# A change to a kernel

A Trainium2 kernel in Tile. Each change is traced through the code before it is run; then its result is given, and at the end why.

## The inputs

From the reference program:

~~~python
D_MODEL = 2048
BATCH = 1
SEQ = 256
DEPTH = 1
GRID_W = 64
CTX_LEN = 256
EPS = 1e-6
ATT_HEADS = 16
ATT_KV_HEADS = 4
ATT_GROUP = ATT_HEADS // ATT_KV_HEADS
ATT_HEAD_DIM = 128
ATT_WIDTH = ATT_HEADS * ATT_HEAD_DIM
ATT_KV_WIDTH = ATT_KV_HEADS * ATT_HEAD_DIM
WINDOW = 128
Q_BLOCK = 128
ROPE_BASE = 10000.0
HG_HEADS = 16
HG_EXPAND = 128
HG_HEAD_V = 128
HG_FDIM = HG_HEADS * HG_EXPAND
HG_VDIM = HG_HEADS * HG_HEAD_V
CHUNK = 64
LB_REST_INIT = 1.5
N_BRANCH = 2
OFF_ATT_Q = 0
OFF_ATT_K = OFF_ATT_Q + ATT_WIDTH
OFF_ATT_V = OFF_ATT_K + ATT_KV_WIDTH
OFF_ATT_G = OFF_ATT_V + ATT_KV_WIDTH
OFF_HG_Q = OFF_ATT_G + ATT_WIDTH
OFF_HG_FF = OFF_HG_Q + HG_FDIM
OFF_HG_FB = OFF_HG_FF + HG_FDIM
OFF_HG_I = OFF_HG_FB + HG_FDIM
OFF_HG_G = OFF_HG_I + HG_VDIM
OFF_MERGE = OFF_HG_G + HG_VDIM
IN_COLS = OFF_MERGE + N_BRANCH * D_MODEL
kernel_name = 'hybrid_hgrn2_swa_sink_block'
_drawn_inputs = setup_inputs
def setup_inputs(seed: int = 0) -> dict:
    key = jax.random.key(seed)
    ks = jax.random.split(key, 17)
    f32 = jnp.float32
    nrm = lambda k, shape: jax.random.normal(k, shape, dtype=f32)
    return {
        'x': nrm(ks[0], (BATCH, SEQ, D_MODEL)),
        'c': nrm(ks[1], (BATCH, D_MODEL)),
        'ctx': nrm(ks[2], (BATCH, CTX_LEN, D_MODEL)),
        'c_ctx': nrm(ks[3], (D_MODEL,)),
        'w_ada': nrm(ks[4], (DEPTH, D_MODEL, 3 * D_MODEL)) * (0.5 * D_MODEL ** -0.5),
        'b_ada': nrm(ks[5], (DEPTH, 3 * D_MODEL)) * 0.02,
        'norm_gain': 1.0 + 0.02 * nrm(ks[6], (DEPTH, D_MODEL)),
        'w_in': nrm(ks[7], (DEPTH, D_MODEL, IN_COLS)) * D_MODEL ** -0.5,
        'b_merge': nrm(ks[8], (DEPTH, N_BRANCH, D_MODEL)) * 0.02,
        'lb_logits_fwd': (0.1 * nrm(ks[9], (DEPTH + 1, HG_FDIM))).at[-1].add(LB_REST_INIT),
        'lb_logits_bwd': (0.1 * nrm(ks[10], (DEPTH + 1, HG_FDIM))).at[-1].add(LB_REST_INIT),
        'hgrn_norm_gain': 1.0 + 0.02 * nrm(ks[11], (DEPTH, HG_VDIM)),
        'w_o_hgrn': nrm(ks[12], (DEPTH, HG_VDIM, D_MODEL)) * HG_VDIM ** -0.5,
        'sink_logits': nrm(ks[13], (DEPTH, ATT_HEADS)) * 0.5,
        'w_o_attn': nrm(ks[14], (DEPTH, ATT_WIDTH, D_MODEL)) * ATT_WIDTH ** -0.5,
        'w_out': nrm(ks[15], (DEPTH, D_MODEL, D_MODEL)) * D_MODEL ** -0.5,
        'final_norm_gain': 1.0 + 0.02 * nrm(ks[16], (D_MODEL,)),
    }
def setup_inputs(seed=0):
    import zlib
    import numpy as np
    out = dict(_drawn_inputs(seed))
    spreads = {}
    factors = {'ctx': 6.502,
     'c_ctx': 3.121,
     'b_ada': 5.965,
     'norm_gain': 8.0,
     'b_merge': 21.596,
     'lb_logits_fwd': 2.936,
     'lb_logits_bwd': 2.984,
     'hgrn_norm_gain': 39.943,
     'sink_logits': 8.0,
     'final_norm_gain': 8.418}
    for name, (base, spread) in spreads.items():
        noise = np.random.default_rng([zlib.crc32(name.encode()), seed]).standard_normal(out[name].shape)
        drawn = base * np.exp(spread * noise) if base else spread * noise
        out[name] = jnp.asarray(drawn.astype(out[name].dtype))
    for name, factor in factors.items():
        out[name] = (out[name] * factor).astype(out[name].dtype)
    return out
~~~

## The kernel

This version passes the check below.

~~~python
from contextlib import ExitStack
import concourse.bass as bass
import concourse.tile as tile
from concourse import mybir
from concourse._compat import with_exitstack
F32 = mybir.dt.float32
F32R = mybir.dt.float32r
U8 = mybir.dt.uint8
AF = mybir.ActivationFunctionType
ALU = mybir.AluOpType
PSUM = bass.MemoryType.PSUM
P = 128
D = 2048
T = 256
KT = D // P
HD = 128
EPS = 1e-6
NEG = -3.0e38
PRIO = 100000
C_Q, C_K, C_V, C_G = 0, 2048, 2560, 3072
C_HQ, C_FF, C_FB, C_HI, C_HG = 5120, 7168, 9216, 11264, 13312
C_MA, C_MB = 15360, 17408
K_ID = 0
K_COS = 128
K_SIN = K_COS + 2 * HD
K_TRI = K_SIN + 2 * HD
K_END = K_TRI + 2 * P
LEVELS = (1, 2, 4, 8, 16, 32, 64)
@with_exitstack
def block_kernel(ctx: ExitStack, tc: tile.TileContext, x, c, cx, c_ctx, w_ada, b_ada, norm_gain, w_in,
                 b_merge, lb_f, lb_b, hg_gain, w_oh, sink, w_oa, w_out, fin_gain, cst, msk, out):
    nc = tc.nc
    pe, act, dve, pool = nc.tensor, nc.scalar, nc.vector, nc.gpsimd
    def pl(name, bufs=1, **kw):
        return tc.tile_pool(name=name, bufs=bufs, **kw)
    base = ctx.enter_context(pl("base"))
    wp = ctx.enter_context(pl("wp"))
    pj = ctx.enter_context(pl("pj", 4, space=PSUM))
    ps = ctx.enter_context(pl("ps", 1, space=PSUM))
    def row_bcast(src, n):
        return bass.AP(src.tensor, src.offset, [[0, P], [1, n]])
    def wload(w, row0, nk, col0, ncol, rp=None):
        raw = (rp or wp).tile([P, 1024], F32, tag="raw", name="raw", bufs=4)
        rv = raw[:, : len(col0) * nk * ncol].rearrange("p (g k c) -> p g k c", g=len(col0), k=nk)
        for g, co in enumerate(col0):
            nc.sync.dma_start(rv[:, g], w[row0: row0 + nk * P, co: co + ncol].rearrange("(k p) c -> p k c", p=P))
        return raw, rv
    def wchunk(w, row0, nk, col0, ncol):
        cl = col0 if isinstance(col0, tuple) else (col0,)
        raw, rv = wload(w, row0, nk, cl, ncol)
        h = wp.tile([P, 1024], F32R, tag="wh", name="wh", bufs=3)
        lo = wp.tile([P, 1024], F32R, tag="wl", name="wl", bufs=3)
        n = len(cl) * nk * ncol
        with tc.high_priority(PRIO):
            act.activation(h[:, :n], raw[:, :n], AF.Copy)
            dve.tensor_tensor(lo[:, :n], raw[:, :n], h[:, :n].bitcast(F32), op=ALU.subtract)
        parts = [(h[:, g * nk * ncol: (g + 1) * nk * ncol].rearrange("p (k c) -> p k c", k=nk),
                  lo[:, g * nk * ncol: (g + 1) * nk * ncol].rearrange("p (k c) -> p k c", k=nk)) for g in range(len(cl))]
        return parts if isinstance(col0, tuple) else parts[0]
    def mm3(o, s, m, first, last):
        pe.matmul(o, s[0], m[0], start=first, stop=False)
        pe.matmul(o, s[0], m[1], start=False, stop=False)
        pe.matmul(o, s[1], m[0], start=False, stop=last)
    def bank(name="pj"):
        return pj.tile([P, 512], F32, tag="pj", name=name)
    def proj_tok_g(w, col0, src, toks, also=None):
        banks = [bank() for _ in toks]
        for k0 in range(0, KT, 2):
            h, lo = wchunk(w, k0 * P, 2, col0, 512)
            for i, t in enumerate(toks):
                for j in range(2):
                    mm3(banks[i], src(k0 + j, t), (h[:, j, :], lo[:, j, :]), k0 + j == 0, k0 + j == KT - 1)
            if also:
                also(k0)
            yield
        return banks
    def proj_tok(*a):
        g = proj_tok_g(*a)
        while True:
            try:
                next(g)
            except StopIteration as e:
                return e.value
    def proj_col_chunk(banks, ch, k0, ntok, nk=4, j0=0):
        h, lo = ch
        for i in range(2):
            cs = slice(i * P, (i + 1) * P)
            for j in range(j0, j0 + nk):
                kt = k0 + j
                mm3(banks[i][:, :ntok], (h[:, j, cs], lo[:, j, cs]), (xH[:, kt, :ntok], xL[:, kt, :ntok]),
                    kt == 0, kt == KT - 1)
    def proj_col(w, col0, ntok):
        banks = [bank() for _ in range(2)]
        for k0 in range(0, KT, 4):
            proj_col_chunk(banks, wchunk(w, k0 * P, 4, col0, 256), k0, ntok)
        return banks
    cs = base.tile([P, K_END], F32, name="cs")
    ident = cs[:, K_ID: K_ID + P]
    mk = base.tile([P, 8, P], U8, name="mk")
    mhalf = base.tile([P, 8], F32, name="mhalf")
    pool.memset(mhalf, -0.5)
    xH = base.tile([P, KT, 512], F32R, tag="xH", name="xH")
    xL = base.tile([P, KT, 512], F32R, tag="xL", name="xL")
    bH = base.tile([P, KT, T], F32R, name="bH")
    bL = base.tile([P, KT, T], F32R, name="bL")
    cols = base.tile([P, P], F32, name="cols")
    lbc = base.tile([P, 4, 16], F32, name="lbc")
    turn = [0]
    def alt():
        turn[0] ^= 1
        return f"al{turn[0] + 1}"
    def rstd_of(ss, n, rs):
        w = ss.shape[1]
        pool.tensor_scalar(rs, ss, 1.0 / n, EPS, op0=ALU.mult, op1=ALU.add)
        pool.tensor_tensor(rs, rs, mhalf[:, :w], op=ALU.pow)
    def x_st(kt, t):
        sl = slice(t * P, (t + 1) * P)
        return xH[:, kt, sl], xL[:, kt, sl]
    def ada_unit(u, rp, cT):
        pa = ps.tile([P, 512], F32, tag="al1", name="pa")
        for k0 in range(0, KT, 4):
            wr = wload(w_ada, k0 * P, 4, (u * 256,), 256, wp if k0 == 8 else rp)[1][:, 0]
            for g in range(4):
                pe.matmul(pa[32 * g: 32 * g + 32, :256], cT[:, k0 + g, :], wr[:, g, :], start=k0 == 0,
                          stop=k0 == KT - 4, tile_position=(0, 32 * g))
        part = rp.tile([P, 256], F32, tag="part", name="part", bufs=2)
        act.activation(part, pa[:, :256], AF.Copy)
        tq = ps.tile([P, 512], F32, tag="tp", name="tq")
        for q in range(2):
            pe.transpose(tq[:, q * P: (q + 1) * P], part[:, q * P: (q + 1) * P], ident)
        red = rp.tile([P, 2, 2], F32, tag="red", name="red", bufs=2)
        dve.tensor_reduce(red, tq[:, :256].rearrange("p (q g r) -> p q r g", q=2, g=4)[:, :, 0:2, :],
                          mybir.AxisListType.X, ALU.add)
        return red
    def gate_chunk(acc, g, k0):
        wr = wload(w_ada, k0 * P, 2, (4096 + 512 * g,), 512)[1][:, 0]
        for j in range(2):
            cc = cg[:, k0 + j: k0 + j + 1]
            if k0 + j == 0:
                dve.tensor_scalar(acc, wr[:, j, :], cc, None, op0=ALU.mult)
            else:
                dve.scalar_tensor_tensor(acc, wr[:, j, :], cc, acc, op0=ALU.mult, op1=ALU.add)
    def gate_end(acc, g):
        tq = ps.tile([P, 512], F32, tag="tp", name="tqg")
        for q in range(4):
            pe.transpose(tq[:, q * P: (q + 1) * P], acc[:, q * P: (q + 1) * P], ident)
        red = base.tile([P, 4], F32, tag="redg", name="redg")
        dve.tensor_reduce(red, tq.rearrange("p (q k) -> p q k", q=4), mybir.AxisListType.X, ALU.add)
        gv = gcol[:, 4 * g: 4 * g + 4]
        dve.tensor_tensor(gv, red, gv, op=ALU.add)
    cg = base.tile([P, KT], F32, name="cg")
    gcol = base.tile([P, KT], F32, name="gcol")
    with pl("st", reuse_waits="tile") as st:
        cT = st.tile([P, KT, 32], F32, name="cT")
        rows = st.tile([P, P], F32, name="rows")
        crow = st.tile([48, P], F32, name="crow")
        rv = lambda a: a.rearrange("(r p) -> r p", p=P)
        with tc.high_priority(3 * PRIO):
            nc.scalar.dma_start(cs[:, :P], cst[:, :P])
            nc.sync.dma_start(crow[0:16, :], c.rearrange("o (r p) -> (o r) p", p=P))
            nc.sync.dma_start(crow[16:32, :], rv(c_ctx))
            nc.sync.dma_start(crow[32:48, :], rv(b_ada[4096:6144]))
            csig = st.tile([32, P], F32, name="csig")
            act.activation(csig, crow[:32], AF.Sigmoid)
            dve.tensor_tensor(crow[:32], csig, crow[:32], op=ALU.mult)
            tp = ps.tile([P, 512], F32, tag="tp", name="tp")
            pe.transpose(tp[:, :48], crow, ident[:48, :48])
            dve.tensor_copy(gcol, tp[:, 32:48])
            dve.tensor_copy(cg, tp[:, 0:16])
            pool.memset(cT, 0.0)
            dve.tensor_copy(cT[:, :, 0:2], tp[:, :32].rearrange("p (i k) -> p k i", i=2))
        xr = [st.tile([P, D], F32, tag=f"xr{i}", name=f"xr{i}") for i in range(4)]
        nc.scalar.dma_start(rows[0:32, :], b_ada[0:4096].rearrange("(r p) -> r p", p=P))
        nc.scalar.dma_start(rows[32:48, :], rv(norm_gain))
        nc.scalar.dma_start(rows[48:80, :], lb_f.rearrange("d (r p) -> (d r) p", p=P))
        nc.scalar.dma_start(rows[80:112, :], lb_b.rearrange("d (r p) -> (d r) p", p=P))
        nc.scalar.dma_start(rows[112:128, :], rv(hg_gain))
        nc.scalar.dma_start(cs[:, P:], cst[:, P:])
        tp = ps.tile([P, 512], F32, tag="tp", name="tp")
        pe.transpose(tp[:, :P], rows, ident)
        dve.tensor_copy(cols, tp[:, :P])
        ssx = st.tile([P, 4], F32, name="ssx")
        ssy = st.tile([P, 4, 4], F32, name="ssy")
        rsx = st.tile([P, 4], F32, name="rsx")
        def load_x():
            for i in range(4):
                with tc.high_priority(2 * PRIO):
                    nc.sync.dma_start(xr[i], (x if i < 2 else cx)[(i % 2) * P: (i % 2 + 1) * P, :])
        def scale_x():
            for i in range(4):
                for n in range(4):
                    sq = base.tile([P, 512], F32, tag="sm", name="sq", bufs=3)
                    act.activation(sq, xr[i][:, n * 512: (n + 1) * 512], AF.Square, accum_out=ssy[:, i, n: n + 1])
                dve.tensor_reduce(ssx[:, i: i + 1], ssy[:, i, :], mybir.AxisListType.X, ALU.add)
                rstd_of(ssx[:, i: i + 1], D, rsx[:, i: i + 1])
                dve.tensor_scalar(xr[i], xr[i], rsx[:, i: i + 1], None, op0=ALU.mult)
        mod = st.tile([P, 2, KT, 2], F32, name="mod")
        def modulation(u, s):
            with tc.high_priority(2 * PRIO):
                modulation_(u, s)
        def modulation_(u, s):
            red = ada_unit(8 * s + u, st, cT)
            bcol = cols[:, 16 * s + 2 * u: 16 * s + 2 * u + 2].unsqueeze(2).to_broadcast([P, 2, 2])
            mv = mod[:, s, 2 * u: 2 * u + 2, :]
            dve.tensor_tensor(mv, red, bcol, op=ALU.add)
            if s == 1:
                dve.tensor_scalar(mv, mv, 1.0, None, op0=ALU.add)
                ngc = cols[:, 32 + 2 * u: 34 + 2 * u].unsqueeze(2).to_broadcast([P, 2, 2])
                dve.tensor_tensor(mv, mv, ngc, op=ALU.mult)
        def bounds():
            l4 = cols[:, 48:112].rearrange("p (d r h) -> p d r h", d=2, r=2)
            lm = st.tile([P, 2, 16], F32, name="lm")
            le = st.tile([P, 2, 2, 16], F32, name="le")
            dve.tensor_tensor(lm, l4[:, :, 0, :], l4[:, :, 1, :], op=ALU.max)
            for r in range(2):
                dve.tensor_tensor(le[:, :, r, :], l4[:, :, r, :], lm, op=ALU.subtract)
            act.activation(le, le, AF.Exp)
            dve.tensor_tensor(lm, le[:, :, 0, :], le[:, :, 1, :], op=ALU.add)
            dve.reciprocal(lm, lm)
            dve.tensor_tensor(lbc[:, 0:2, :], le[:, :, 0, :], lm, op=ALU.mult)
            dve.tensor_scalar(lbc[:, 2:4, :], lbc[:, 0:2, :], -1.0, 1.0, op0=ALU.mult, op1=ALU.add)
            mkf = wp.tile([P, 1024], F32, tag="raw", name="mkf", bufs=4)
            nc.sync.dma_start(mkf, msk)
            dve.tensor_copy(mk.rearrange("p a b -> p (a b)"), mkf)
        modulation(0, 0)
        load_x()
        modulation(0, 1)
        scale_x()
        first = [(bank(), bank()), (bank(), bank()),
                 tuple(ps.tile([P, 512], F32, tag=tg, name="pf") for tg in ("o", "al2"))]
        for u in range(8):
            ch = wchunk(w_in, 2 * u * P, 2, (C_FF, C_FB), 256)
            if u % 2 == 0:
                ch2 = wchunk(w_in, 2 * u * P, 4, C_FF + 256, 256)
            if u < 7:
                for s in range(2):
                    modulation(u + 1, s)
            if u == 1:
                bounds()
            for kt in range(2 * u, 2 * u + 2):
                tk = ps.tile([P, 512], F32, tag="tp", name="tk")
                for i in range(4):
                    pe.transpose(tk[:, i * P: (i + 1) * P], xr[i][:, kt * P: (kt + 1) * P], ident)
                xm = base.tile([P, 512], F32, tag="sm", name="xm", bufs=3)
                for i in range(2):
                    ts_ = slice(i * T, (i + 1) * T)
                    dve.tensor_scalar(xm[:, ts_], tk[:, ts_], mod[:, 1, kt, i: i + 1], mod[:, 0, kt, i: i + 1],
                                      op0=ALU.mult, op1=ALU.add)
                act.activation(xH[:, kt, :], xm, AF.Copy)
                dve.tensor_tensor(xL[:, kt, :], xm, xH[:, kt, :].bitcast(F32), op=ALU.subtract)
            proj_col_chunk(first[0], ch[0], 2 * u, 512, 2)
            proj_col_chunk(first[1], ch[1], 2 * u, 512, 2)
            proj_col_chunk(first[2], ch2, 4 * (u // 2), 512, 2, 2 * (u % 2))
    biases = {}
    def bias_row(row, n):
        bb = base.tile([P, 512], F32, tag="bb", name="bb", bufs=2)
        nc.gpsimd.dma_start(bb, row_bcast(b_merge[row: row + 1, n * 512: (n + 1) * 512], 512))
        return bb
    hp = ctx.enter_context(pl("hg", reuse_waits="tile"))
    zero = hp.tile([P, 1], F32, name="zero")
    pool.memset(zero, 0.0)
    zeros = zero.to_broadcast([P, T])
    def forget(banks, d, h0, F):
        for i in range(2):
            sg = base.tile([P, 512], F32, tag="sm", name="sg", bufs=3)
            act.activation(sg, banks[i], AF.Sigmoid)
            dve.tensor_scalar(F[:, i, :], sg, lbc[:, 2 + d, h0 + i: h0 + i + 1],
                              lbc[:, d, h0 + i: h0 + i + 1], op0=ALU.mult, op1=ALU.add)
    def pair(g, p, v, vc, gate, F, banks_q):
        h0 = 4 * g + 2 * p
        hs = slice(2 * p * HD, (2 * p + 2) * HD)
        A = hp.tile([P, 4, 512], F32, tag="A", name="A")
        X2 = hp.tile([P, 2048], F32, tag="X2", name="X2")
        E = X2[:, :1024].rearrange("p (d h t) -> p d h t", d=2, h=2)
        qk = hp.tile([P, 2, 512], F32, tag="qk", name="qk")
        qT, ksum = qk[:, 0, :], qk[:, 1, :]
        so = hp.tile([P, 2, 512], F32, tag="so", name="so")
        Kmt = hp.tile([P, 2, 512], F32, tag="Km", name="Kmt")
        def v3(ap):
            return ap.rearrange("p (h t) -> p h t", h=2)
        for d in range(2):
            act.activation(v3(A[:, 3 * d, :]), F[d][:, :, 0:T], AF.Identity, scale=-1.0, bias=1.0)
        for i in range(2):
            pool.memset(E[:, 0, i, T - 1: T], 1.0)
            pool.memset(E[:, 1, i, 0:1], 1.0)
            fa = F[0][:, i, T + 1: 512]
            ea = E[:, 0, i, 0: T - 1]
            rev = lambda a: bass.AP(a.tensor, a.offset + T - 2, [list(a.ap[0]), [-1, T - 1]])
            dve.tensor_tensor_scan(rev(ea), rev(fa), zeros[:, : T - 1], 1.0, ALU.mult, ALU.add)
            dve.tensor_tensor_scan(E[:, 1, i, 1:T], F[1][:, i, T: 511], zeros[:, : T - 1], 1.0, ALU.mult, ALU.add)
        for d in range(2):
            dve.scalar_tensor_tensor(E[:, d], F[d][:, :, T:512], -1.0, E[:, d], op0=ALU.add, op1=ALU.mult)
        wT = X2[:, 1024:].rearrange("p (a s) -> p a s", a=8)
        for d in range(2):
            tw = ps.tile([P, 512], F32, tag="tp", name="tw")
            for i in range(2):
                for s in range(2):
                    pe.transpose(tw[:, (2 * i + s) * P: (2 * i + s + 1) * P], E[:, d, i, s * P: (s + 1) * P], ident)
            act.activation(wT[:, 4 * d: 4 * d + 4, :], tw.rearrange("p (a b) -> p a b", a=4), AF.Copy)
        S = so[:, 0, :].rearrange("p (d h v) -> p d h v", d=2, h=2)
        sb = ps.tile([P, 512], F32, tag=alt(), name="sb")
        for d in range(2):
            for i in range(2):
                o = sb[:, (2 * d + i) * HD: (2 * d + i + 1) * HD]
                for s in range(2):
                    pe.matmul(o, wT[:, 4 * d + 2 * i + s, :], vc[:, s, (2 * p + i) * HD: (2 * p + i + 1) * HD],
                              start=s == 0, stop=s == 1)
        act.activation(so[:, 0, :], sb, AF.Copy, scale=-1.0)
        for i in range(2):
            sg = base.tile([P, 512], F32, tag="sm", name="sgq", bufs=3)
            act.activation(sg[:, :T], banks_q[i][:, :T], AF.Sigmoid)
            dve.tensor_tensor(qT[:, i * T: (i + 1) * T], banks_q[i][:, :T], sg[:, :T], op=ALU.mult)
        dve.tensor_tensor(v3(A[:, 2, :]), v3(qT), F[0][:, :, 0:T], op=ALU.mult)
        dve.tensor_tensor(v3(A[:, 1, :]), v3(qT), F[1][:, :, 0:T], op=ALU.mult)
        dve.tensor_tensor(ksum, A[:, 0, :], A[:, 3, :], op=ALU.add)
        AT = X2[:, :1024].rearrange("p (a t) -> p a t", a=8)
        dg = ps.tile([P, 512], F32, tag=alt(), name="dg")
        for a in range(4):
            sl = slice(a * P, (a + 1) * P)
            pe.matmul(dg[:, sl], ksum[:, sl], qT[:, sl], start=True, stop=True)
        act.activation(AT[:, 0:4, :], dg.rearrange("p (a b) -> p a b", a=4), AF.Copy)
        TT = X2[:, 1024:]
        Tcur, toff = None, 0
        Af = A.rearrange("p a t -> p (a t)")
        pst = list(Af.ap[0])
        def mix(a0, da, t0, nt, b):
            return bass.AP(Af.tensor, Af.offset + a0 * 512 + t0,
                           [pst, [2 * b, nt // (2 * b)], [da * 512 + b, 2], [1, b]])
        b = 1
        while b <= 128:
            al = ps.tile([P, 512], F32, tag=alt(), name="al")
            if b < 128:
                Km = Kmt[:, LEVELS.index(b) % 2, :]
                act.activation(Km.rearrange("p (n two b) -> p n two b", two=2, b=b), mix(0, 3, 0, 512, b), AF.Copy)
                for a in range(4):
                    sl = slice(a * P, (a + 1) * P)
                    pe.matmul(al[:, sl].rearrange("p (n two b) -> p n two b", two=2, b=b), Km[:, sl],
                              mix(1, 1, a * P, P, b), start=True, stop=True)
                m = mk[:, LEVELS.index(b), :].unsqueeze(1).to_broadcast([P, 4, P])
                dve.copy_predicated(AT[:, 0:4, :], m, al.rearrange("p (a b) -> p a b", a=4))
            else:
                for i in range(2):
                    t0, t1 = slice(i * T, i * T + P), slice(i * T + P, (i + 1) * T)
                    pe.matmul(al[:, 2 * i * P: (2 * i + 1) * P], A[:, 0, t0], A[:, 2, t1], start=True, stop=True)
                    pe.matmul(al[:, (2 * i + 1) * P: (2 * i + 2) * P], A[:, 3, t1], A[:, 1, t0], start=True, stop=True)
                act.activation(AT[:, 4:8, :], al.rearrange("p (a b) -> p a b", a=4), AF.Copy)
            n2 = 512 // (2 * b)
            if b == 1:
                even = [F[d][:, :, 0:T].rearrange("p h (n two) -> p h n two", two=2)[:, :, :, 0] for d in range(2)]
                odd = [F[d][:, :, 0:T].rearrange("p h (n two) -> p h n two", two=2)[:, :, :, 1] for d in range(2)]
            else:
                tv = Tcur.rearrange("p d (n two) -> p d n two", two=2)
                even, odd = tv[:, :, :, 0], tv[:, :, :, 1]
            Tn = TT[:, toff: toff + 2 * n2].rearrange("p (d n) -> p d n", d=2)
            if b == 1:
                for d in range(2):
                    for a, par, f in ((d, 0, odd[d]), (2 + d, 1, even[d])):
                        av = v3(A[:, a, :]).rearrange("p h (n two) -> p h n two", two=2)[:, :, :, par]
                        dve.tensor_tensor(av, av, f, op=ALU.mult)
                    dve.tensor_tensor(v3(Tn[:, d, :]), even[d], odd[d], op=ALU.mult)
            else:
                for a0, par, f in ((0, 0, odd), (2, 1, even)):
                    av = A[:, a0: a0 + 2, :].rearrange("p a (n two b) -> p a n two b", two=2, b=b)[:, :, :, par, :]
                    if b == 128 and a0 == 0:
                        dve.tensor_tensor(av[:, 1], av[:, 1], f[:, 1].unsqueeze(2).to_broadcast([P, n2, b]),
                                          op=ALU.mult)
                    elif b == 128:
                        dve.tensor_tensor(av[:, 0], av[:, 0], f[:, 0].unsqueeze(2).to_broadcast([P, n2, b]),
                                          op=ALU.mult)
                    else:
                        dve.tensor_tensor(av, av, f.unsqueeze(3).to_broadcast([P, 2, n2, b]), op=ALU.mult)
                if b < 128:
                    dve.tensor_tensor(Tn, even, odd, op=ALU.mult)
            Tcur = Tn
            toff += 2 * n2
            b *= 2
        ob = ps.tile([P, 2, 2, HD], F32, tag="o", name="ob")
        for t in range(2):
            tq = slice(t * P, (t + 1) * P)
            for i in range(2):
                o = ob[:, t, i, :]
                hv = slice((2 * p + i) * HD, (2 * p + i + 1) * HD)
                ht = slice(i * T + t * P, i * T + (t + 1) * P)
                pe.matmul(o, AT[:, 2 * i + t, :], v[:, t, hv], start=True, stop=False)
                pe.matmul(o, AT[:, 4 + 2 * i + (1 - t), :], v[:, 1 - t, hv], start=False, stop=False)
                pe.matmul(o, A[:, 2, ht], S[:, 0, i, :], start=False, stop=False)
                pe.matmul(o, A[:, 1, ht], S[:, 1, i, :], start=False, stop=True)
        srs = hp.tile([P, 8], F32, tag="ss", name="ss", bufs=2)
        ss, rs = srs[:, :4], srs[:, 4:]
        ot = so[:, 1, :].rearrange("p (t h v) -> p t h v", t=2, h=2)
        for t in range(2):
            for i in range(2):
                act.activation(ot[:, t, i, :], ob[:, t, i, :], AF.Square, accum_out=ss[:, 2 * t + i: 2 * t + i + 1])
        rstd_of(ss, HD, rs)
        for t in range(2):
            for i in range(2):
                dve.scalar_tensor_tensor(ot[:, t, i, :], ob[:, t, i, :], rs[:, 2 * t + i: 2 * t + i + 1],
                                         gate[:, t, (2 * p + i) * HD: (2 * p + i + 1) * HD],
                                         op0=ALU.mult, op1=ALU.mult)
        to = ps.tile([P, 2, 2, HD], F32, tag="tp", name="to")
        for i in range(2):
            for t in range(2):
                pe.transpose(to[:, i, t, :], ot[:, t, i, :], ident)
        for i in range(2):
            h = h0 + i
            gc = cols[:, 112 + h: 113 + h]
            tv = to[:, i].rearrange("p t v -> p (t v)")
            act.activation(bH[:, h, :], tv, AF.Copy, scale=gc)
            dve.scalar_tensor_tensor(bL[:, h, :], tv, gc, bH[:, h, :].bitcast(F32), op0=ALU.mult, op1=ALU.subtract)
    for g in range(4):
        for p in range(2):
            h0 = 4 * g + 2 * p
            F = [None if h0 == 2 and d == 0 else
                 hp.tile([P, 2, 512], F32, tag=f"F{d}", name=f"F{d}", bufs=2 - d) for d in range(2)]
            if g == 0 and p == 0:
                F1 = hp.tile([P, 2, 512], F32, tag="F0", name="F1", bufs=2)
                forget(first[0], 0, h0, F[0])
                forget(first[1], 1, h0, F[1])
                forget(first[2], 0, h0 + 2, F1)
            else:
                if h0 == 2:
                    F[0] = F1
                else:
                    forget(proj_col(w_in, C_FF + h0 * HD, 512), 0, h0, F[0])
                forget(proj_col(w_in, C_FB + h0 * HD, 512), 1, h0, F[1])
            if p == 0:
                acc = hp.tile([P, 2, 512], F32, tag="acc", name="acc")[:, 0, :]
                bv = proj_tok(w_in, C_HI + 512 * g, x_st, range(4), lambda k0: gate_chunk(acc, g, k0))
                v = hp.tile([P, 2, 512], F32, tag="v", name="v")
                vc = hp.tile([P, 2, 512], F32, tag="vc", name="vc")
                for t in range(4):
                    act.activation((v if t < 2 else vc)[:, t % 2, :], bv[t], AF.Copy)
                gate_end(acc, g)
                bg = proj_tok(w_in, C_HG + 512 * g, x_st, range(2))
                gate = hp.tile([P, 2, 512], F32, tag="gate", name="gate")
                for t in range(2):
                    sg = base.tile([P, 512], F32, tag="sm", name="sgg", bufs=3)
                    act.activation(sg, bg[t], AF.Sigmoid)
                    dve.tensor_tensor(gate[:, t, :], bg[t], sg, op=ALU.mult)
            banks_q = proj_col(w_in, C_HQ + h0 * HD, T)
            if h0 == 14:
                for n in range(2):
                    biases[0, n] = bias_row(0, n)
            pair(g, p, v, vc, gate, F, banks_q)
    def b_st(kt, t):
        sl = slice(t * P, (t + 1) * P)
        return bH[:, kt, sl], bL[:, kt, sl]
    y = [None] * 4
    def merge_gate(bm, n, row, dst):
        bb = biases.pop((row, n), None)
        if bb is None:
            bb = bias_row(row, n)
        for t in range(2):
            dve.tensor_tensor(dst[:, t, :], bm[t], bb, op=ALU.add)
            act.activation(dst[:, t, :], dst[:, t, :], AF.Sigmoid)
    def part_a(n):
        by = proj_tok(w_oh, n * 512, b_st, range(2))
        for t in range(2):
            dve.tensor_tensor(y[n][:, t, :], by[t], y[n][:, t, :], op=ALU.mult)
    for n in range(4):
        bm = proj_tok(w_in, C_MA + n * 512, x_st, range(2))
        y[n] = (hp.tile([P, 2, 512], F32, tag="F0", name="y", bufs=2) if n < 2 else
                hp.tile([P, 2, 512], F32, tag=("F1", "vc")[n - 2], name="y"))
        merge_gate(bm, n, 0, y[n])
        if n == 2:
            part_a(0)
    for n in range(1, 4):
        part_a(n)
    XH, XL = xH[:, :, T:], xL[:, :, T:]
    def k_mov(j):
        return XH[:, 2 * j: 2 * j + 2, :], XL[:, 2 * j: 2 * j + 2, :]
    def v_st(kt, j):
        r, co = 8 + 2 * kt + j // 2, (j % 2) * HD
        return XH[:, r, co: co + HD], XL[:, r, co: co + HD]
    def split(dh, dl, src, **kw):
        act.activation(dh, src, AF.Copy, **kw)
        dve.tensor_tensor(dl, src, dh.bitcast(F32), op=ALU.subtract)
    sgb = {}
    Q_TAGS = (("v", "qk"), ("gate", "so"))
    G_TAGS = ("Km", "acc")
    at = hp
    with tc.manual_schedule(engines={mybir.EngineType.PE}):
        sk = at.tile([P, 16], F32, name="sk")
        nc.gpsimd.dma_start(sk, row_bcast(sink, 16))
        def rope(dst, src, t):
            cos = cs[:, K_COS + t * HD: K_COS + (t + 1) * HD].unsqueeze(1).to_broadcast([P, 4, HD])
            dve.tensor_tensor(dst, src.rearrange("p (h d) -> p h d", h=4), cos, op=ALU.mult)
            tmp = base.tile([P, 4, 2, 2, 32], F32, tag="bb", name="rt", bufs=2)
            sv = src.rearrange("p (h a s d) -> p h a s d", h=4, a=2, s=2)
            sn = cs[:, K_SIN + t * HD: K_SIN + (t + 1) * HD].rearrange("p (a s d) -> p a s d", a=2, s=2)
            for s in range(2):
                dve.tensor_tensor(tmp[:, :, :, s, :], sv[:, :, :, 1 - s, :],
                                  sn[:, :, s, :].unsqueeze(1).to_broadcast([P, 4, 2, 32]), op=ALU.mult)
            tf = tmp.rearrange("p h a s d -> p h (a s d)")
            dve.tensor_tensor(dst, dst, tf, op=ALU.add)
        bk = proj_tok(w_in, C_K, x_st, range(4))
        kr = at.tile([P, 4, 4, HD], F32, tag="A", name="kr")
        for t in range(4):
            if t < 2:
                rope(kr[:, t], bk[t], t)
            else:
                act.activation(kr[:, t], bk[t].rearrange("p (h d) -> p h d", h=4), AF.Copy)
        bv = proj_tok(w_in, C_V, x_st, range(4))
        for t in range(4):
            rows = slice(8 + 2 * t, 10 + 2 * t)
            split(XH[:, rows, :], XL[:, rows, :], bv[t].rearrange("p (r c) -> p r c", r=2))
        def keys():
            for t in range(4):
                tk = ps.tile([P, 512], F32, tag="tp", name="tkk")
                for j in range(4):
                    pe.transpose(tk[:, j * P: (j + 1) * P], kr[:, t, j, :], ident)
                dst = [X[:, t // 2: 8: 2, (t % 2) * P: (t % 2 + 1) * P] for X in (XH, XL)]
                split(dst[0], dst[1], tk.rearrange("p (j t) -> p j t", j=4))
                yield
        def group_in(j, st):
            bq = yield from proj_tok_g(w_in, C_Q + 512 * j, x_st, range(2))
            def turn_q(t):
                qr = base.tile([P, 4, HD], F32, tag="bb", name="qr", bufs=2)
                rope(qr, bq[t], t)
                yield
                tk = ps.tile([P, 512], F32, tag="tp", name="tkq")
                for i in range(4):
                    pe.transpose(tk[:, i * P: (i + 1) * P], qr[:, i, :], ident)
                qh, ql = [X[:, t].rearrange("p h t -> p (h t)") for X in st["q"]]
                act.activation(qh, tk, AF.Copy, scale=HD ** -0.5)
                dve.scalar_tensor_tensor(ql, tk, HD ** -0.5, qh.bitcast(F32), op0=ALU.mult, op1=ALU.subtract)
            turning = [turn_q(t) for t in range(2)]
            next(turning[0])
            st["q"] = [at.tile([P, 2, 4, P], F32R, tag=tg, name="qTa") for tg in Q_TAGS[j % 2]]
            st["g"] = at.tile([P, 4, T], F32, tag=G_TAGS[j % 2], name="ga")
            for hf in range(2):
                bg = [bank() for _ in range(2)]
                for k0 in range(0, KT, 4):
                    proj_col_chunk(bg, wchunk(w_in, k0 * P, 4, C_G + 512 * j + 256 * hf, 256), k0, T)
                    yield
                    if (hf, k0) == (0, 4):
                        next(turning[0], None)
                    if (hf, k0) == (0, 0):
                        next(turning[1])
                    if (hf, k0) == (0, 12):
                        next(turning[1], None)
                for i in range(2):
                    sg = base.tile([P, 512], F32, tag="bb", name="sga", bufs=2)
                    act.activation(sg[:, :T], bg[i][:, :T], AF.Sigmoid)
                    dve.tensor_tensor(st["g"][:, 2 * hf + i, :], bg[i][:, :T], sg[:, :T], op=ALU.mult)
        def attend(sts):
            prs, pTs = {}, {}
            def scores(n):
                j, t, i = n // 8, n // 4 % 2, n % 4
                h = 4 * j + i
                sc = ps.tile([P, 512], F32, tag=alt(), name="sc")
                mm3(sc.rearrange("p (a k) -> p a k", a=2), [X[:, t, i, :] for X in sts[j]["q"]], k_mov(j), True, True)
                mt = sc[:, (1 - t) * P: (2 - t) * P]
                tri = cs[:, K_TRI + t * P: K_TRI + (t + 1) * P]
                mx = at.tile([P, 4], F32, tag="mx", name="mx", bufs=4)
                dve.tensor_tensor(mt, mt, tri, op=ALU.add)
                dve.tensor_reduce(mx[:, 0:1], sc, mybir.AxisListType.X, ALU.max)
                dve.tensor_scalar(mx[:, 1:2], mx[:, 0:1], sk[:, h: h + 1], -1.0, op0=ALU.max, op1=ALU.mult)
                pr = base.tile([P, 512], F32, tag="sm", name="pr", bufs=3)
                act.activation(pr, sc, AF.Exp, bias=mx[:, 1:2], accum_out=mx[:, 2:3])
                act.activation(mx[:, 3:4], sk[:, h: h + 1], AF.Exp, bias=mx[:, 1:2])
                dve.tensor_tensor(mx[:, 2:3], mx[:, 2:3], mx[:, 3:4], op=ALU.add)
                dve.reciprocal(mx[:, 2:3], mx[:, 2:3])
                act.activation(pr, pr, AF.Copy, scale=mx[:, 2:3])
                prs[n] = pr
            def turned(n):
                i = n % 4
                if i == 0:
                    pTs[n // 4] = [at.tile([P, 4, 4, P], F32R, tag=tg, name="pT") for tg in ("A", "X2")]
                pT = pTs[n // 4]
                tk = ps.tile([P, 4, P], F32, tag="tp", name="tkp")
                for q in range(4):
                    pe.transpose(tk[:, q, :], prs[n][:, q * P: (q + 1) * P], ident)
                split(pT[0][:, :, i, :], pT[1][:, :, i, :], tk)
            def values(m):
                j, t = m // 2, m % 2
                pT = pTs[m]
                ob = ps.tile([P, 512], F32, tag="o", name="oba")
                for kt in range(4):
                    mm3(ob, v_st(kt, j), [X[:, kt].rearrange("p h t -> p (h t)") for X in pT], kt == 0, kt == 3)
                br = base.tile([P, 4, P], F32, tag="bb", name="br", bufs=2)
                dve.tensor_tensor(br, ob.rearrange("p (h t) -> p h t", h=4), sts[j]["g"][:, :, t * P: (t + 1) * P],
                                  op=ALU.mult)
                hs = slice(4 * j, 4 * j + 4)
                split(bH[:, hs, t * P: (t + 1) * P], bL[:, hs, t * P: (t + 1) * P], br)
            for n in range(35):
                if n < 32:
                    with tc.high_priority(2 * PRIO):
                        scores(n)
                yield
                with tc.high_priority(2 * PRIO):
                    if n % 4 == 2 and n > 2:
                        values(n // 4 - 1)
                    if 2 <= n < 34:
                        turned(n - 2)
                yield
        def run(g):
            for _ in g:
                pass
        def weave(g, filler, n):
            for _ in g:
                for _ in range(n):
                    next(filler, None)
            run(filler)
        def gates_b(n):
            sgb[n] = yield from proj_tok_g(w_in, C_MB + n * 512, x_st, range(2))
        def fill(sts):
            for j in range(1, 4):
                yield from group_in(j, sts[j])
            yield from gates_b(0)
            sg0 = hp.tile([P, 2, 512], F32, tag=G_TAGS[0], name="sgb")
            merge_gate(sgb[0], 0, 1, sg0)
            sgb[0] = sg0
            yield from gates_b(1)
        sts = [{} for _ in range(4)]
        weave(keys(), group_in(0, sts[0]), 2)
        weave(attend(sts), fill(sts), 1)
    xv = [at.tile([P, D], F32, tag=tg, name="xv") for tg in ("A", "X2")]
    fg = [at.tile([P, 1024], F32, tag=tg, name="fg") for tg in Q_TAGS[0]]
    gt = [at.tile([P, 1024], F32, tag=tg, name="gt") for tg in Q_TAGS[1]]
    for t in range(2):
        nc.sync.dma_start(xv[t], x[t * P: (t + 1) * P, :])
        nc.sync.dma_start(fg[t], row_bcast(fin_gain[t * 1024: (t + 1) * 1024], 1024))
    def part_b(n):
        by = proj_tok(w_oa, n * 512, b_st, range(2))
        for t in range(2):
            yt = base.tile([P, 512], F32, tag="sm", name="yt", bufs=3)
            dve.tensor_tensor(yt, by[t], sgb[n][:, t, :], op=ALU.mult)
            dve.tensor_tensor(y[n][:, t, :], y[n][:, t, :], yt, op=ALU.add)
            tk = ps.tile([P, 4, P], F32, tag="tp", name="tky")
            for i in range(4):
                pe.transpose(tk[:, i, :], y[n][:, t, i * P: (i + 1) * P], ident)
            ks = slice(4 * n, 4 * n + 4)
            split(XH[:, ks, t * P: (t + 1) * P], XL[:, ks, t * P: (t + 1) * P], tk)
    for n in range(4):
        part_b(n)
        if n < 3:
            sgn = at.tile([P, 2, 512], F32, tag=G_TAGS[(n + 1) % 2], name="sgb")
            merge_gate(sgb[n + 1], n + 1, 1, sgn)
            sgb[n + 1] = sgn
        if n < 2:
            sgb[n + 2] = proj_tok(w_in, C_MB + (n + 2) * 512, x_st, range(2))
    def y_st(kt, t):
        sl = slice(t * P, (t + 1) * P)
        return XH[:, kt, sl], XL[:, kt, sl]
    ones = base.tile([P, 512], F32, tag="sm", name="ones", bufs=3)[:, :P]
    pool.memset(ones, 1.0)
    for n in range(4):
        pg = ps.tile([P, 512], F32, tag="o", name="pg")
        dg = base.tile([P, 4, P], F32, tag="bb", name="dgm", bufs=2)
        for q in range(4):
            dve.tensor_scalar(dg[:, q, :], ident, gcol[:, 4 * n + q: 4 * n + q + 1], None, op0=ALU.mult)
        pe.matmul(pg, ones, dg.rearrange("p q c -> p (q c)"), start=True, stop=True)
        act.activation(gt[n // 2][:, (n % 2) * 512: (n % 2 + 1) * 512], pg, AF.Copy)
    fin = at.tile([P, 14], F32, name="fin")
    ssf = fin[:, :10].rearrange("p (t n) -> p t n", t=2)
    rsf = fin[:, 10:12]
    def settle(t, bo, c0, width, slot, gain=True):
        cl = slice(c0, c0 + width)
        ch = slice(c0 % 1024, c0 % 1024 + width)
        ht = base.tile([P, 512], F32, tag="bb", name="ht", bufs=2)[:, :width]
        dve.tensor_tensor(ht, bo, gt[c0 // 1024][:, ch], op=ALU.mult)
        dve.tensor_tensor(xv[t][:, cl], xv[t][:, cl], ht, op=ALU.add)
        sq = base.tile([P, 512], F32, tag="sm", name="fsq", bufs=3)[:, :width]
        act.activation(sq, xv[t][:, cl], AF.Square, accum_out=ssf[:, t, slot: slot + 1])
        if gain:
            dve.tensor_tensor(xv[t][:, cl], xv[t][:, cl], fg[c0 // 1024][:, ch], op=ALU.mult)
    for n in range(3):
        bo = proj_tok(w_out, n * 512, y_st, range(2))
        for t in range(2):
            settle(t, bo[t], n * 512, 512, n)
    bo = [bank() for _ in range(2)]
    for k0 in range(0, KT, 4):
        h, lo = wchunk(w_out, k0 * P, 4, D - 512, 256)
        for t in range(2):
            for j in range(4):
                mm3(bo[t][:, :256], y_st(k0 + j, t), (h[:, j, :], lo[:, j, :]), k0 + j == 0, k0 + j == KT - 1)
    for k0 in range(0, KT, 4):
        raw, _ = wload(w_out, k0 * P, 4, (D - 256,), 256)
        rv = raw.rearrange("p (k c) -> p k c", k=4)
        ks = slice(k0, k0 + 4)
        with tc.high_priority(PRIO):
            split(bH[:, ks, :], bL[:, ks, :], rv)
    for t in range(2):
        settle(t, bo[t][:, :256], D - 512, 256, 3)
    for t in range(2):
        be = bank()
        for kt in range(KT):
            mm3(be[:, :256], y_st(kt, t), (bH[:, kt, :], bL[:, kt, :]), kt == 0, kt == KT - 1)
        settle(t, be[:, :256], D - 256, 256, 4, False)
        tot = fin[:, 12 + t: 13 + t]
        dve.tensor_reduce(tot, ssf[:, t, :], mybir.AxisListType.X, ALU.add)
        rs = rsf[:, t: t + 1]
        rstd_of(tot, D, rs)
        for c0, c1, on_act in ((0, 512, True), (512, 1024, False), (1024, 1536, True), (1536, D, False)):
            o_ = xv[t][:, c0: c1]
            if on_act:
                act.activation(o_, o_, AF.Copy, scale=rs)
            else:
                e = min(c1, D - 256)
                dve.tensor_scalar(xv[t][:, c0: e], xv[t][:, c0: e], rs, None, op0=ALU.mult)
                if e < c1:
                    dve.scalar_tensor_tensor(xv[t][:, e: c1], xv[t][:, e: c1], rs, fg[1][:, e - 1024: c1 - 1024],
                                             op0=ALU.mult, op1=ALU.mult)
            (nc.scalar if on_act else nc.sync).dma_start(out[t * P: (t + 1) * P, c0: c1], o_)
def _constants():
    import numpy as np
    cst = np.zeros((P, K_END), np.float32)
    cst[:, K_ID: K_ID + P] = np.eye(P, dtype=np.float32)
    tok = np.arange(T)
    row, col = (tok // 64).astype(np.float32), (tok % 64).astype(np.float32)
    inv = (1.0 / (np.float32(10000.0) ** (np.arange(0, 64, 2, dtype=np.float32) / np.float32(64)))).astype(np.float32)
    ar, ac = row[:, None] * inv[None], col[:, None] * inv[None]
    ang = np.concatenate([ar, ar, ac, ac], axis=-1).astype(np.float32)
    sign = np.repeat(np.array([-1, 1, -1, 1], np.float32), 32)
    cos, sin = np.cos(ang), np.sin(ang) * sign
    for t in range(2):
        cst[:, K_COS + t * HD: K_COS + (t + 1) * HD] = cos[t * P: (t + 1) * P]
        cst[:, K_SIN + t * HD: K_SIN + (t + 1) * HD] = sin[t * P: (t + 1) * P]
    i, j = np.arange(P)[:, None], np.arange(P)[None, :]
    cst[:, K_TRI: K_TRI + P] = np.where(i >= j, 0.0, NEG)
    cst[:, K_TRI + P: K_TRI + 2 * P] = np.where(j >= i, 0.0, NEG)
    msk = np.zeros((P, 8, P), np.float32)
    for n, b in enumerate(LEVELS):
        msk[:, n] = (i // (2 * b) == j // (2 * b)) & (i // b != j // b)
    return cst, msk.reshape(P, 8 * P)
def kernel(**inputs):
    import numpy as np
    import concourse.bacc as _bacc
    from concourse.bass_utils import run_bass_kernel_spmd as _run
    a = {n: np.asarray(v) for n, v in inputs.items()}
    cst, msk = _constants()
    ins = {
        "x": a["x"][0], "c": a["c"], "ctx": a["ctx"][0], "c_ctx": a["c_ctx"], "w_ada": a["w_ada"][0],
        "b_ada": a["b_ada"][0], "norm_gain": a["norm_gain"][0], "w_in": a["w_in"][0], "b_merge": a["b_merge"][0],
        "lb_logits_fwd": a["lb_logits_fwd"], "lb_logits_bwd": a["lb_logits_bwd"],
        "hgrn_norm_gain": a["hgrn_norm_gain"][0], "w_o_hgrn": a["w_o_hgrn"][0], "sink_logits": a["sink_logits"],
        "w_o_attn": a["w_o_attn"][0], "w_out": a["w_out"][0], "final_norm_gain": a["final_norm_gain"],
        "const": cst, "mask": msk,
    }
    nc = _bacc.Bacc("TRN2", target_bir_lowering=False, num_devices=1)
    arrays, args = {}, []
    for name, v in ins.items():
        v = np.ascontiguousarray(v)
        arrays[f"in_{name}_dram"] = v
        args.append(nc.dram_tensor(f"in_{name}_dram", v.shape, mybir.dt.from_np(v.dtype), kind="ExternalInput").ap())
    args.append(nc.dram_tensor("out_0_dram", (T, D), F32, kind="ExternalOutput").ap())
    with tile.TileContext(nc, schedule_with_timeline_sim=True) as tc:
        block_kernel(tc, *args)
    r = _run(nc, [arrays], core_ids=[0])
    return np.ascontiguousarray(r.results[0]["out_0_dram"]).reshape(1, T, D)
~~~

## The check

Each version is built for the chip and then run in the instruction-level simulator with its race detector on. The run must end, and the outputs must be finite and agree with the reference within bounds. A version can fail by a data race, a semaphore race, a deadlock, NaN or inf, wrong values, a read of memory that it has not written, or a refusal by the build. The simulator fills memory that was never written with NaN and refuses most reads of bytes that still belong to an earlier tile. Tile gives a tile its slot at its first write; tiles of one tag take their slots in the order in which the code first writes them, while other ready work may be reordered; a deadlock over slots is found when the kernel is built.

## Change 1, to the kernel above

~~~diff
--- before.py
+++ after.py
@@ -333,11 +333,21 @@
                 Km = Kmt[:, LEVELS.index(b) % 2, :]
                 act.activation(Km.rearrange("p (n two b) -> p n two b", two=2, b=b), mix(0, 3, 0, 512, b), AF.Copy)
                 for a in range(4):
-                    sl = slice(a * P, (a + 1) * P)
-                    pe.matmul(al[:, sl].rearrange("p (n two b) -> p n two b", two=2, b=b), Km[:, sl],
-                              mix(1, 1, a * P, P, b), start=True, stop=True)
-                m = mk[:, LEVELS.index(b), :].unsqueeze(1).to_broadcast([P, 4, P])
-                dve.copy_predicated(AT[:, 0:4, :], m, al.rearrange("p (a b) -> p a b", a=4))
+                    for c in range(2):
+                        s0 = a * P + 64 * c
+                        t0 = s0 if b < 64 else a * P + 64 * (1 - c)
+                        o = al[64 * c: 64 * c + 64, t0: t0 + 64]
+                        if b < 64:
+                            o = o.rearrange("p (n two b) -> p n two b", two=2, b=b)
+                            mv = mix(1, 1, t0, 64, b)
+                        else:
+                            mv = A[:, 2 - c, t0: t0 + 64]
+                        pe.matmul(o, Km[:, s0: s0 + 64], mv, start=True, stop=True, tile_position=(0, 64 * c))
+                for c in range(2):
+                    hf = slice(64 * c, 64 * c + 64)
+                    tf = hf if b < 64 else slice(64 * (1 - c), 64 * (1 - c) + 64)
+                    m = mk[hf, LEVELS.index(b), tf].unsqueeze(1).to_broadcast([64, 4, 64])
+                    dve.copy_predicated(AT[hf, 0:4, tf], m, al[hf, :].rearrange("p (a b) -> p a b", a=4)[:, :, tf])
             else:
                 for i in range(2):
                     t0, t1 = slice(i * T, i * T + P), slice(i * T + P, (i + 1) * T)
~~~

### Trace

1. The diff has one hunk, inside `pair`, branch `b < 128`.
- Matmul part: one 128×128 matmul per `a` becomes two 64×64 matmuls per `a`. They write PSUM tile `al` (tags `al1`/`al2` of pool `ps`, one bank each), read `Km` and `A`, and pass `tile_position=(0, 64 * c)`. New names are `s0`, `t0`, `o`, `mv`.
- Copy part: one `copy_predicated` over 128 partitions becomes two over 64. They read `mk` and `al` and write `AT`. New names are `hf`, `tf`. No tile, tag or size changes.

2. Which entries does the mask select? `msk[:, n] = (i // (2 * b) == j // (2 * b)) & (i // b != j // b)`.
- For b ≤ 32, 2b divides 64, so i and j share a 64-half: only the diagonal 64×64 blocks hold ones.
- For b = 64, i//128 == j//128 always holds and i//64 != j//64 is required: only the off-diagonal blocks hold ones.
The new code uses `tf = hf` for b < 64 and the opposite half for b = 64. These are exactly the blocks with ones, so no selected entry is dropped.

3. Matmul indices for b < 64. The old result at partition i, column a·128+j, used stationary `Km[:, a*128+i]` and moving element j of `mix(1, 1, a * P, P, b)`.
- b=1, a=0, c=0: s0=t0=0, o=`al[0:64, 0:64]`, `mix` dims [2,32],[513,2],[1,1], 64 elements. `o` is rearranged to n=32, two=2, b=1.
- b=8, a=2, c=1: s0=t0=320, o=`al[64:128, 320:384]`, stationary `Km[:, 320:384]`, `mix` dims [16,4],[520,2],[1,8].
- b=32, a=3, c=1: s0=t0=448, dims [64,1],[544,2],[1,32]. The reads are A[1] columns 448..479 and A[2] columns 480..511. The highest flat offset is 512+448+544+31=1535, inside the 2048 of `Af`.
Does `mix` from t0 keep the parity of blocks? t0 is a multiple of 64, hence of 2b, so even blocks still come from A[1] and odd blocks from A[2]. Output partition 64c+r takes `Km` column a·128+64c+r, the same pairing as the old i.

4. Matmul indices for b = 64. The old moving operand had dims [128,1],[576,2],[1,64]: local columns 0..63 from A[1], local columns 64..127 from A[2].
- a=0, c=0: t0=64, `mv = A[:, 2, 64:128]`, o=`al[0:64, 64:128]`. The upper half takes A[2], as required.
- a=0, c=1: t0=0, `mv = A[:, 1, 0:64]`, o=`al[64:128, 0:64]`. The lower half takes A[1].
- a=3, c=0: t0=448, `A[:, 2, 448:512]`, the last columns of the row.
`2 - c` agrees with the old selection in every case.

5. Do the copies read only bytes this `al` has written? For b < 64, c=0 reads partitions 0..63 at columns a·128+0..63, and c=1 reads partitions 64..127 at a·128+64..127. These are the `o` ranges of step 3. For b = 64, c=0 reads a·128+64..127 and c=1 reads a·128+0..63, the ranges of step 4. The unwritten halves of the bank, still holding the previous `al`, `dg` or `sb` tile, lie outside the slice `[:, :, tf]`. All three operands have shape [64,4,64].
`AT[:, 0:4, :]` is fully written beforehand by `act.activation(AT[:, 0:4, :], dg...)`, so the later `ob` matmuls read written bytes wherever the copies do not write. `mk` is written by `bounds()` at u == 1, before any `pair`.

6. Written-bits. Each of the eight matmuls has `start=True, stop=True`. The Trainium skill, page "PSUM — Partial Sum Buffer", states that a first matmul clears bits and not data over the bank and the quadrants it writes. The c=0 matmuls clear quadrants 0–1 and the c=1 matmuls quadrants 2–3. At a=1, c=0 the bits of the a=0 columns are cleared while their values stay. Nothing accumulates into `al`, so every output is an overwrite.

7. Operand legality on TensorE. Both SBUF operands start at partition 0 with K=128, which gives row position 0. The output starts at partition 0 or 64, equal to the column position `64 * c`, and M=64 matches `Km[:, s0: s0 + 64]`. The Trainium skill, page "TensorE: Matmul & The Clock Gate", requires the position to match these start partitions, at 0/32/64/96. It also lists column tiling at 2× as a mode. Operands are F32 as before, and `ada_unit` also runs F32 column tiles. Each output is 64 columns in one bank.

8. Is there a bank collision between the two column tiles? All eight matmuls are on row tile 0. The PSUM page of step 6 allows different column tiles in one bank on disjoint partitions and forbids only different row tiles. Partitions 0..63 and 64..127 are disjoint. Neighbours on TensorE are the previous level's matmuls (for b=1, the `dg` matmuls) in the other `al` tag, and the b=128 matmuls, also a separate tile from `alt()`. Against VectorE, Tile orders both copies after the matmuls they read. The next writer of the slot comes after the release of the tile. The removed block held no manual waits.

9. The VectorE half-partition instruction. For c=1 the mask `mk[64:128, ...]`, the data `al[64:128, :]` and the output `AT[64:128, ...]` all start at partition 64. For c=0 all start at 0. The Trainium skill, page "VectorE: DVE Perf Modes", warns of a refusal and of a hang when SBUF inputs start in different partitions or quadrants. `hf` is the partition slice of all three operands, so neither condition arises. Only one input lies in PSUM. The U8 mask offset is element-aligned at any byte.

10. Ordering on `A` and `Km`. The in-place `dve.tensor_tensor(av, av, f...)` updates of `A` follow the matmuls in program order, and Tile tracks those reads. The `mix` pattern uses the same tensor and form, and `A[:, 2 - c, ...]` is a plain slice. `Km` alternates halves of `Kmt` unchanged.

11. Shadowed names. `c` hides the kernel argument only within `pair`, which never uses it. `t0` is reassigned in the b=128 branch before use, and `mix` has its own parameter `t0`. `o` is reassigned in the `ob` loop. `sl` is no longer set in this branch and is not read after it. `m` and `hf` are local.

12. Weighing. The selected blocks, operand sources and read ranges all match by hand, and no certain fault appears. The riskiest new access is the PSUM read of a bank that is now only half written. It is closed by `tf = hf if b < 64 else slice(64 * (1 - c), ...)` mirroring `t0 = s0 if b < 64 else a * P + 64 * (1 - c)`. A smaller risk remains in the builder's handling of 64-wide column tiles, whose code is not printed. The version is expected to pass.

Verdict before the run: it passes the check (chance of passing: 88 in 100).

### Result

The version passed the check. It also gave the right result on a Trainium2 chip.

## Why change 1 passed

A near version read memory that it had not written, or went out of bounds:

~~~text
RuntimeError: Attempt to read data for psum tensor al_1905 (id: 70) accessed memory that's potentially conflicting with
  - sb_1880 (line 301, id: 68)
~~~

From that version to this one:

~~~diff
--- before.py
+++ after.py
@@ -344,6 +344,9 @@
                             mv = A[:, 2 - c, t0: t0 + 64]
                         pe.matmul(o, Km[:, s0: s0 + 64], mv, start=True, stop=True, tile_position=(0, 64 * c))
-                m = mk[:, LEVELS.index(b), :].unsqueeze(1).to_broadcast([P, 4, P])
-                dve.copy_predicated(AT[:, 0:4, :], m, al.rearrange("p (a b) -> p a b", a=4))
+                for c in range(2):
+                    hf = slice(64 * c, 64 * c + 64)
+                    tf = hf if b < 64 else slice(64 * (1 - c), 64 * (1 - c) + 64)
+                    m = mk[hf, LEVELS.index(b), tf].unsqueeze(1).to_broadcast([64, 4, 64])
+                    dve.copy_predicated(AT[hf, 0:4, tf], m, al[hf, :].rearrange("p (a b) -> p a b", a=4)[:, :, tf])
             else:
                 for i in range(2):
~~~

The eight 64×64 matmuls write 8×64×64 = 32768 of the 128×512 = 65536 elements of `al`, so any wider read reaches an earlier tile's bytes. The check's rule, seen in the near version's message, is that such a read is refused.

The `for c in range(2)` copies prevent this. `hf` and `tf = hf if b < 64 else slice(64 * (1 - c), ...)` mirror `s0` and `t0`, and `msk` has ones only in those blocks.

The near version kept `dve.copy_predicated(AT[:, 0:4, :], m, al.rearrange(...))`, which reads the whole bank; the mask did not exempt it. `alt()` alternates two one-slot tags over `sb`, `dg` and `al`, so the `al` of b = 1 follows `sb` in its slot. This fits `al_1905` against `sb_1880`; the level is likely, as the message does not name it. In the original kernel the same line was safe because four 128×128 matmuls filled `al`.

The Trainium skill, page "PSUM — Partial Sum Buffer", states that bytes a matmul does not write keep their old data and stay readable. With the mask zero there, the near version would likely be right on a chip (not run).

The trace in hindsight. The forecast was right. Step 5 decided it by matching the copy ranges to the `o` ranges of steps 3 and 4, and it named `sb` among the stale tiles. The indices in steps 3 and 4 recount correctly, 1535 included.

Step 1 is false in "New names are `s0`, `t0`, `o`, `mv`": `o` and `t0` already stood in `pair`. Step 11 covered their reuse.

Steps 7, 8 and 10 rested partly on builder and Tile code that is not printed: column tiles, slot release and tracking of the `mix` pattern. The build and the chip run settle step 12's doubt about 64-wide F32 column tiles for this kernel.

To carry over. When matmuls are narrowed to write only part of a PSUM tile, compare every reader's full access pattern with the written blocks, masked readers such as `copy_predicated` included, and confirm that the mask has no ones outside those blocks.
